# A change to a kernel

A Trainium2 kernel in raw Bass. Each change is traced through the code before it is run; then its result is given, and at the end why.

## The inputs

From the reference program:

~~~python
D_MODEL = 1024
BATCH = 1
SEQ = 512
DEPTH = 2
DEC_BATCH = 8
DEC_SEQ = 8
PAST_LEN = 4096
PAGE_SIZE = 128
N_META = 16
H_RET = 4
DK_RET = 128
DV_RET = 128
H_HGRN = 4
DK_HGRN = 128
DV_HGRN = 128
D_RET = H_RET * DV_RET
D_HGRN = H_HGRN * DV_HGRN
D_IN_AB = 2 * H_RET * DK_RET + 2 * D_RET + 2 * H_HGRN * DK_HGRN + 2 * D_HGRN
D_MIX_AB = D_RET + D_HGRN
RET_CHUNK = 128
HGRN_CHUNK = 16
ROPE_BASE = 10000.0
D_RNN = 1024
N_LRU_BLOCKS = 8
LRU_BLOCK = D_RNN // N_LRU_BLOCKS
CONV_W_LRU = 4
LRU_C = 8.0
D_FF = 2816
CONV_W_FFN = 3
LN_EPS = 1e-5
DEEPNORM_ALPHA = (2.0 * DEPTH) ** 0.25
DEEPNORM_BETA = (8.0 * DEPTH) ** -0.25
kernel_name = 'hybrid_retention_hgrn2_rglru_convffn_step'
~~~

The reference program's inputs, by name, type and shape:

~~~text
x_prompt: float32 [1, 512, 1024]
x_sample: float32 [8, 8, 1024]
state_ret: float32 [8, 4, 128, 128]
state_hgrn: float32 [8, 4, 128, 128]
state_rglru_h: float32 [8, 1024]
state_rglru_conv: float32 [8, 3, 1024]
state_ffn_conv: float32 [2, 8, 2, 2816]
meta_tokens: float32 [16, 1024]
w_in_ab: float32 [1024, 4096]
w_out_ab: float32 [1024, 1024]
hgrn_lb_logits: float32 [3, 512]
hgrn_norm_w: float32 [128]
w_in_c: float32 [1024, 2048]
conv_w_c: float32 [4, 1024]
conv_b_c: float32 [1024]
w_gate_a: float32 [8, 128, 128]
b_gate_a: float32 [1024]
w_gate_x: float32 [8, 128, 128]
b_gate_x: float32 [1024]
lru_lambda: float32 [1024]
w_out_c: float32 [1024, 1024]
ln_mix_g: float32 [2, 1024]
ln_mix_b: float32 [2, 1024]
ln_ffn_g: float32 [2, 1024]
ln_ffn_b: float32 [2, 1024]
w_ffn_up: float32 [2, 1024, 5632]
ffn_conv_w: float32 [2, 3, 2816]
ffn_conv_b: float32 [2, 2816]
w_ffn_down: float32 [2, 2816, 1024]
~~~

## The kernel

This version passes the check below. Parts that the changes do not touch are left out, as marked.

~~~python
from contextlib import ExitStack
import numpy as np
import concourse.bass as bass
from concourse import mybir
F32 = mybir.dt.float32
F32R = mybir.dt.float32r
BF16 = mybir.dt.bfloat16
I8 = mybir.dt.int8
ALU = mybir.AluOpType
ACT = mybir.ActivationFunctionType
P = 128
D = 1024
KT = D // P
META, SEQ, NB, NS = 16, 512, 8, 8
NP = META + SEQ
T = NP + NB * NS
HT = T // 2
BLK = NP // P
TAIL = T - BLK * P
TP = NP - BLK * P
HEADS = 4
PAST = 4096
DFF = 2816
FT = DFF // P
GROUPS = [6, 8, 8]
ALPHA = float((2.0 * 2) ** 0.25)
EPS = 1e-5
LRU_C = 8.0
LEVELS = [1, 2, 4, 8, 16, 32, 64]
CW = 4
FW = 3
LU = CW - 1 + NP + NB * (NS + CW - 1)
FU = FW - 1 + NP + NB * (NS + FW - 1)
SCRW = 620
PARTS = 4
U_OUTAB = PARTS * 2 * HEADS
U_FFN0 = U_OUTAB + KT
N_FFN = 2 * FT + KT * len(GROUPS)
U_RNN = U_FFN0 + N_FFN
U_OUTC = U_RNN + 2 * KT
U_FFN1 = U_OUTC + KT
U_ALL = U_FFN1 + N_FFN
def ffn_order():
    order, first = [], 0
    for g, n in enumerate(GROUPS):
        for j in range(first, first + n):
            order += [("u", j, g, first), ("v", j, g, first)]
        for m in range(KT):
            order.append(("d", m, g, first))
        first += n
# ... lines 51 to 56 stand in the diff
    order = [("r", 0), ("r", 1)]
    for m in range(2, KT, 2):
        order += [("r", m), ("r", m + 1), ("g", m - 2), ("g", m - 1)]
    return order + [("g", KT - 2), ("g", KT - 1)]
MIXER = mixer_order()
GATES_AFTER = {2: 0, 3: 1, 5: 2, 6: 3, 9: 4, 10: 5, 12: 6, 13: 7}
DECAY_AT = {4: 0, 7: 1, 11: 2, 14: 3}
ROOT_AT = {5: 0, 8: 1, 12: 2, 15: 3}
GATED_AT = {6: 0, 10: 1, 14: 2}
CONV_AT = {0: 0, 1: 1, 2: 2, 4: 3, 7: 4, 8: 5, 11: 6, 12: 7}
H_STAGES = ([("begin", -15), ("diagonal", -12)] + [(f"level{i}", -14 + 3 * i) for i in range(1, 3)] + [("values", -7)]
            + [(f"level{i}", -14 + 3 * i) for i in range(3, 8)]
            + [("keys", 9), ("states", 12), ("output", 14), ("sample", 17), ("moment", 17), ("steps", 18), ("norm", 27)])
R_STAGES = [("rope_k", -22), ("rope_q", -15), ("keys", -9), ("scores", -8), ("kept", -7), ("values", -5), ("states", -3),
            ("output", -1), ("sample", 1), ("mean", 1), ("moment", 3), ("steps", 3), ("norm", 5)]
R_LAST = {"sample": 0, "mean": 0, "moment": 2, "steps": 2, "norm": 4}
def schedule():
    at = {}
    for n in range(2 * HEADS):
        end = KT * PARTS * (n + 1)
        for name, slot in (H_STAGES if n % 2 == 0 else R_STAGES):
            if n == 2 * HEADS - 1 and name in R_LAST:
                slot = R_LAST[name]
            at.setdefault(divmod(end + slot, KT), []).append((name, n))
    for stages in at.values():
        stages.sort(key=lambda x: x[1])
    return at
def ahead(u, m):
    return [u + 2] if m < KT - 3 else {KT - 3: [u + 2, u + 3], KT - 2: [u + 3], KT - 1: []}[m]
def unit_tiles(u):
    for base in (U_FFN0, U_FFN1):
        if base <= u < base + N_FFN and FFN[u - base][0] == "d":
            return GROUPS[FFN[u - base][2]]
    return KT
def layout(names):
    at, out = 0, {}
    for name, w in names:
        out[name] = (at, w)
        at += w
    return out, at
CONST, NCONST = layout([
    ("ident", P), ("mean_d", P), ("mean_h", P), ("cos", T), ("sin", T),
    ("dmask", HEADS * (2 * P + TAIL)), ("wq", HEADS * (2 * P + TAIL)), ("wk", HEADS * 3), ("rdec", HEADS * 3),
    ("batch", NB), ("eps", 1), ("zero", 4),
])
PARAM, NPARAM = layout([
    ("ln_mix_g", 2 * KT), ("ln_mix_b", 2 * KT), ("ln_ffn_g", 2 * KT), ("ln_ffn_b", 2 * KT),
    ("conv_w_c", CW * KT), ("conv_b_c", KT), ("b_gate_a", KT), ("b_gate_x", KT), ("lru_lambda", KT),
    ("ffn_conv_w", 2 * FW * FT), ("ffn_conv_b", 2 * FT), ("lb", 3 * HEADS), ("norm_w", 1),
    ("h0", KT * NB), ("lconv0", KT * NB * (CW - 1)), ("fconv0", 2 * FT * NB * (FW - 1)),
])
SMALL, NSMALL = layout([
    ("h_p", KT), ("h_s", KT * NB), ("lc_p", KT * (CW - 1)), ("lc_s", KT * NB * (CW - 1)),
# ... lines 110 to 112 left out
EVEN, ODD = 0, 2 * P
# ... lines 114 to 116 left out
def constants():
# ... lines 118 to 124 left out
    half = P // 2
# ... lines 126 to 136 left out
    scale = P ** -0.5
    dm, wq, wk, dec = [], [], [], []
    for g in gamma:
        full = np.where(i[None, :] >= i[:, None], g ** np.maximum(i[None, :] - i[:, None], 0.0), 0.0) * scale
        part = np.zeros((P, TAIL))
        ok = (seq[None, :] == seq[:, None]) & (off[None, :] >= off[:, None])
        part[:TAIL] = np.where(ok, g ** np.maximum(off[None, :] - off[:, None], 0.0), 0.0) * scale
# ... lines 144 to 146 left out
        col[:, 0] = g ** (P - 1.0 - i) * scale
        col[:, 1] = g ** (i * 1.0) * scale
        col[:TAIL, 2] = g ** (length - 1.0 - off) * scale
# ... lines 150 to 170 left out
def trunk(nc, xT, xP, weights, gates, params, consts, tables, s_ret, s_hgrn, yT, ret_out, hgrn_out, small_out):
    with ExitStack() as ctx:
        def sb(name, shape, dt=F32):
            return ctx.enter_context(nc.sbuf_tensor(name, shape, dt))
        def sem(name):
            return ctx.enter_context(nc.semaphore(name))
# ... lines 177 to 185 left out
        Y = sb("Y", [P, KT, T])
        S = sb("S", [P, 13, SCRW])
# ... lines 188 to 192 left out
        C = sb("C", [P, NCONST])
        W = sb("W", [P, NPARAM])
        M = sb("M", [P, NMASK], I8)
        small = KV[:].rearrange("p a b -> p (a b)")[:, 0:NSMALL]
        lbc = sb("lbc", [P, 8 * HEADS])
        lam = sb("lam", [P, 7 * KT])
        GW = S0[:].rearrange("p a b c -> p (a b c)")
        PS = ctx.enter_context(nc.psum_tensor("PS", [P, 8, 512], F32))
        acc = [PS[:, 0:2, :], PS[:, 2:4, :]]
        SC = PS[:, 4:6, :].rearrange("p a b -> p (a b)")
        OT = PS[:, 6:8, :].rearrange("p a b -> p (a b)")
        side = [SC, OT]
        def const(name, a=0, b=None, rows=P):
            at, w = CONST[name]
            return C[0:rows, at + a:at + (w if b is None else b)]
        def par(name, i, n=1):
            at, _ = PARAM[name]
            return W[:, at + i:at + i + n]
        def out_small(name, i, n):
            at, _ = SMALL[name]
            return small[:, at + i:at + i + n]
        def halves(row):
            return row.rearrange("p (a b) -> p a b", a=2)
        def batches(row, b=NB):
            return row.rearrange("p (b s) -> p b s", b=b)
        w_raw = [sem(f"weights_loaded{i}") for i in range(RAWS)]
        w_first = [[sem(f"weights{i}_half{j}_loaded") for j in range(2)] for i in range(2)]
        w_first_hi, w_first_lo = sem("first_weights_hi"), sem("first_weights_lo")
        w_hi, w_lo = sem("weights_hi"), sem("weights_lo")
        full = [sem("acc0_full"), sem("acc1_full")]
        free = [sem("acc0_free"), sem("acc1_free")]
        loaded = sem("inputs_loaded")
        gw_loaded = sem("gate_weights_loaded")
        x_loaded = [sem(f"x{i}_loaded") for i in range(KT)]
        x_hi, x_lo = sem("x_hi_ready"), sem("x_lo_ready")
        vt_sb, vt_ps, v_ok = sem("values_in_sbuf"), sem("values_turned_in_psum"), sem("values_ready")
        st_in = [sem("even_states_loaded"), sem("odd_states_loaded")]
        st_out, st_new = sem("states_stored"), sem("states_stepped")
        act_s, dve_s, pool_s = sem("act_step"), sem("dve_step"), sem("pool_step")
        lb_a, lb_d = sem("bound_act"), sem("bound_dve")
        cleared = sem("scores_cleared")
        kw_ok = sem("kq_ready")
        kt_ps, kt_ok = sem("keys_turned_in_psum"), sem("keys_turned")
        vx_ok = sem("values_by_sample_ready")
        kk_ok = sem("level_keys_packed")
        z_ok, sc_ps, at_ok = sem("level_operands"), sem("scores_in_psum"), sem("scores_kept")
        ds_ps, dx_ps, sc_ok = sem("state_steps_in_psum"), sem("sample_steps_in_psum"), sem("states_ready")
        o_ps, o_sb, o_sq, st_ps, cen, rstd, mixn, mix_hi, mix_lo = (
            sem("o_in_psum"), sem("o_kept"), sem("o_squared"), sem("o_moments_in_psum"), sem("o_centred"),
            sem("o_rstd_ready"), sem("o_mixed"), sem("mixed_hi"), sem("mixed_lo"))
        u_sb, conv, gel, hmul, h_hi, h_lo = (sem("u_in_sbuf"), sem("conv_done"), sem("gelu_done"), sem("h_ready"),
                                             sem("h_hi_ready"), sem("h_lo_ready"))
# ... lines 245 to 250 stand in the diff
        xc_ok = sem("xc_ready")
        la, aa, w2, mult, hsc = sem("log_a_ready"), sem("a_ready"), sem("one_minus_a2_ready"), sem("sqrt_ready"), sem("h_scanned")
        gate_ps, gate_sb = sem("gates_in_psum"), sem("gates_in_sbuf")
        lam_a, half_b = sem("lambda_exp"), sem("half_biases_ready")
        y_out = sem("outputs_stored")
        block = ctx.enter_context(nc.Block())
        def steps(eng, chain):
            count = {}
            def done(ins, signal=None, value=None):
                s = chain if signal is None else signal
                count[id(s)] = count.get(id(s), 0) + 1
                ins.then_inc(s, 1)
                eng.wait_ge(s, value or count[id(s)])
            return done
        def slot_used(eng, u):
            eng.wait_ge(full[u % 2], u // 2 + 1)
        def weights_ready(eng, u):
            if u < 2:
                eng.wait_ge(w_first_lo, 3 + u)
            else:
                eng.wait_ge(w_lo, u - 1)
        def groups_done(half, m):
            groups = [g for rows in NORM_ROWS[0:half] for g in rows] + [g for g in NORM_ROWS[half] if g[0] <= m]
            return len(groups)
        def is_h(n):
            return n % 2 == 0
        def span(half):
            return slice(half * HT, half * HT + HT)
# ... lines 279 to 285 stand in the diff
            two = S[:, i:i + 2, :].rearrange("p a b -> p (a b)")[:, 0:2 * T]
            return two if j is None else two[:, j * T:(j + n) * T]
        def at_row(n):
            return HAT if is_h(n) else RAT
        def o_row(n):
            return HO if is_h(n) else RO
        def sq_row(n):
            return HSQ if is_h(n) else RSQ
        def odd(a):
            return ODD <= a < BLK * P
        def keys_row(n, a, b):
            return s(QR if odd(a) else KL, a, b) if is_h(n) else Y[:, R_K, a:b]
        def q_state(n, a, b):
            return s(KL if odd(a) else QR, a, b) if is_h(n) else Y[:, R_QS, a:b]
        def right_half(i, sz, a, b):
            return s(i, a, b).rearrange("p (n t w) -> p n t w", t=2, w=sz)[:, :, 1, :]
        def in_two(base, other, dims):
            return bass.AP(tensor=S, offset=base.offset,
                           ap=[list(base.ap[0]), [other.offset - base.offset, 2]] + dims)
        def by_place(row):
            return row.rearrange("p (e c w) -> p e c w", e=2, w=P)
        def by_place_of(col):
            return col.rearrange("p (e c w) -> p e c w", e=2, c=1).broadcast_to([P, 2, BLK // 2, P])
        @block.sync
        def _(sp):
            x_tiles = xP.rearrange("(k p) t -> p k t", p=P)
            half = KT * P // 2
            def first_weights(i, j):
                cols = slice(j * half, j * half + half)
                sp.dma_start(raw[:, i, cols], weights[i, :, cols]).then_inc(w_first[i][j], 16)
            def load_x(k):
                sp.dma_start(Y[:, k, :], x_tiles[:, k, :]).then_inc(x_loaded[k], 16)
            load_x(0)
            first_weights(0, 0)
            first_weights(1, 0)
            load_x(1)
            load_x(2)
            first_weights(0, 1)
            first_weights(1, 1)
            for k in range(3, KT):
                load_x(k)
            sp.dma_start(W[:], params).then_inc(loaded, 16)
            sp.dma_start(M[:], tables).then_inc(loaded, 16)
            sp.dma_start(C[:], consts).then_inc(loaded, 16)
            for u in range(RAWS, U_ALL):
                n = unit_tiles(u) * P
                weights_ready(sp, u - RAWS)
                sp.dma_start(raw[:, u % RAWS, 0:n], weights[u, :, 0:n]).then_inc(w_raw[u % RAWS], 16)
                if u == U_FFN0:
                    sp.wait_ge(st_out, 32 * 2 * HEADS)
                    sp.dma_start(GW, gates).then_inc(gw_loaded, 16)
            for half in range(2):
                for m in range(KT):
                    sp.wait_ge(ln_x, (3 * 2 + half) * KT + m + 1)
                    sp.dma_start(yT[m * P:m * P + P, span(half)], Y[:, m, span(half)]).then_inc(y_out, 16)
            sp.dma_start(small_out, small).then_inc(y_out, 16)
            sp.wait_ge(y_out, 16 * 2 * KT + 16)
        @block.gpsimd
        def _(pool):
            def load_states(n):
                src = (s_hgrn if is_h(n) else s_ret)[:, n // 2, :, :].rearrange("b d v -> d b v")
                pool.dma_start(S0[:, n % 2, :, :], src).then_inc(st_in[n % 2], 16)
            def store_states(n):
                pool.wait_ge(st_new, n + 1)
                dst = hgrn_out if is_h(n) else ret_out
                pool.dma_start(dst[1:1 + NB, n // 2, :, :].rearrange("b d v -> d b v"),
                               S0[:, n % 2, :, :]).then_inc(st_out, 16)
                pool.dma_start(dst[0, n // 2, :, :], Sc[:, BLK + 1, :]).then_inc(st_out, 16)
            def clear_scores():
                pool.memset(s(HAT), 0.0).then_inc(cleared, 1)
            clear_scores()
            load_states(0)
            load_states(1)
            for n in range(2 * HEADS):
                if is_h(n) and n + 2 < 2 * HEADS:
                    pool.wait_ge(o_ps, n + 1)
                    clear_scores()
                store_states(n)
                if n + 2 < 2 * HEADS:
                    pool.wait_ge(st_out, 32 * (n + 1))
                    load_states(n + 2)
            pool.wait_ge(st_out, 32 * 2 * HEADS)
            for ln in range(3):
                for half in range(2):
                    for m in range(KT):
# ... lines 371 to 376 stand in the diff
                pe.matmul(dst, wh, h, start=first, stop=False)
                pe.matmul(dst, wh, lo, start=False, stop=False)
                return pe.matmul(dst, wl, h, start=False, stop=last)
            def gemm(u, hi, lo, k_ready=None, k0=0, both=False, side=None, per=1):
                n = unit_tiles(u)
                for k in range(n):
                    if k_ready:
                        pe.wait_ge(k_ready, k0 + k // per + 1)
                    cols = slice(k * P, k * P + P)
                    for i in range(2 if both else 1):
                        a = acc[(u + i) % 2]
                        slot = (u + i) % SLOTS
                        if u == 0 and k % 4 == 0:
                            pe.wait_ge(w_first_lo, k // 2 + i + 1)
                        elif k == 0:
                            weights_ready(pe, u + i)
                        if k == 0 and u + i >= 2:
                            pe.wait_ge(free[(u + i) % 2], (u + i) // 2)
                        for half in range(2):
                            t = slice(half * HT, half * HT + HT)
                            mm = products(a[:, half, 0:HT], whi[:, slot, cols], wlo[:, slot, cols],
                                          hi[:, k, t], lo[:, k, t], k == 0, k == n - 1)
                        if k == n - 1:
                            mm.then_inc(full[(u + i) % 2], 1)
                    if side:
                        side(u, k)
                        if both:
                            side(u + 1, k)
            def half_product(u, half, k, hi, lo, signal=None):
                n = unit_tiles(u)
                cols = slice(k * P, k * P + P)
                if half == 0 and k == 0:
                    weights_ready(pe, u)
                    pe.wait_ge(free[u % 2], u // 2)
                mm = products(acc[u % 2][:, half, 0:HT], whi[:, u % SLOTS, cols], wlo[:, u % SLOTS, cols],
                              hi[:, k, span(half)], lo[:, k, span(half)], k == 0, k == n - 1)
                if k == n - 1 and half:
                    mm.then_inc(full[u % 2], 1)
                elif k == n - 1 and signal is not None:
                    mm.then_inc(signal, 1)
            def last_tiles(u, ln):
                n = unit_tiles(u)
                for half in range(2):
                    for i in range(2):
                        for k in range(n):
                            half_product(u + i, half, k, hhi, hlo, first_half)
                            if half and i == 0 and k == n // 2:
                                moments_of_first_half(ln)
                if ln == 3:
                    moments_of_second_half(ln)
            def first_tiles(u, ln):
                for half in range(2):
                    lags = LAGS if half == 0 else [0, 0]
                    for step in range(KT + max(lags)):
                        if step < KT:
                            pe.wait_ge(x_lo, KT * (1 + 2 * ln + half) + step + 1)
                        for i, lag in enumerate(lags):
# ... lines 434 to 463 left out
            def level(n, i):
# ... lines 465 to 468 left out
                bank, within = PS[:, 4 + i % 2, :], [[2 * sz, P // (2 * sz)], [1, sz]]
# ... lines 470 to 518 left out
            def mean_of(row):
                for half in range(2):
                    mm = pe.matmul(PS[:, 4 + half, 0:HT], const("mean_h"), s(row, half * HT, half * HT + HT),
# ... lines 522 to 547 left out
            def moments_of_first_half(ln):
                pe.wait_ge(sums, ln + 1)
                for i in range(2):
                    mm = pe.matmul(PS[:, 4 + 2 * i, 0:HT], const("mean_d"), s(Z0 + i, 0, HT), start=True, stop=True)
                mm.then_inc(ln_ps, 1)
            def moments_of_second_half(ln):
                rows = [(s(Z0), Y[:, KT - 2, :], Y[:, KT - 1, :]), (s(Z1), s(T0), s(T1))]
                pe.wait_ge(y_half, 4 * ln + 4)
                pe.wait_ge(sq_ok, (KT + 2) * ln + KT + 2)
                for i in range(2):
                    for j, row in enumerate(rows[i]):
                        mm = pe.matmul(PS[:, 5 + 2 * i, 0:HT], const("mean_d"), row[:, HT:T], start=j == 0, stop=j == 2)
                mm.then_inc(ln_ps, 1)
            def ffn(layer):
                ub = U_FFN0 if layer == 0 else U_FFN1
                for i, (kind, j, g, first) in enumerate(FFN):
# ... lines 564 to 567 left out
                    elif kind == "d":
                        gemm(ub + i, hhi, hlo, h_lo, FT * layer + first)
# ... lines 570 to 582 left out
            def gates(m):
# ... lines 584 to 586 left out
                for g in range(2):
                    for half in range(2):
                        mm = pe.matmul(PS[:, 4 + 2 * g + half, 0:HT], GW[:, g * D + m * P:g * D + m * P + P],
                                       Y[:, m, half * HT:half * HT + HT], start=True, stop=True)
# ... lines 591 to 603 left out
        def _(act):
# ... lines 605 to 607 left out
            def weights_hi(u):
# ... lines 609 to 614 left out
                act.activation(whi[:, u % SLOTS, 0:n], raw[:, u % RAWS, 0:n], ACT.Copy).then_inc(w_hi, 1)
            def first_hi(i, j):
# ... lines 617 to 619 left out
                act.activation(whi[:, i, cols], raw[:, i, cols], ACT.Copy).then_inc(w_first_hi, 1)
            def evac_head(n, part):
# ... lines 622 to 627 left out
                if part == 2:
                    if n:
                        act.wait_ge(vt_ps, n)
                    done(act.activation(halves(s(VT)), a[:, :, 0:HT], ACT.Copy), vt_sb)
                    act.sem_inc(f, 1)
                elif is_h(n):
                    if part == 0:
                        done(act.activation(halves(Y[:, R_F, :]), a[:, :, 0:HT], ACT.Tanh, scale=0.5), f, u // 2 + 1)
                    elif part == 1:
                        done(act.activation(halves(Y[:, R_HQ, :]), a[:, :, 0:HT], ACT.Copy), f, u // 2 + 1)
                    else:
                        done(act.activation(halves(Y[:, R_HG, :]), a[:, :, 0:HT], ACT.Silu), f, u // 2 + 1)
                elif part == 3:
                    done(act.activation(halves(Y[:, R_RG, :]), a[:, :, 0:HT], ACT.Silu), f, u // 2 + 1)
                else:
                    row, swapped = [(R_K, R_KS), (R_Q, R_QS)][part]
                    h = P // 2
                    done(act.activation(halves(Y[0:h, swapped, :]), a[h:P, :, 0:HT], ACT.Copy))
                    done(act.activation(halves(Y[h:P, swapped, :]), a[0:h, :, 0:HT], ACT.Copy))
                    done(act.activation(halves(Y[:, row, :]), a[:, :, 0:HT], ACT.Copy), f, u // 2 + 1)
            def values(n):
                act.wait_ge(vt_ps, n + 1)
                done(act.activation(V[:, n % 2, 0:BLK, :], OT[:, 0:BLK * P].rearrange("p (b d) -> p b d", b=BLK), ACT.Copy))
                done(act.activation(V[0:TAIL, n % 2, BLK, :], OT[0:TAIL, BLK * P:BLK * P + P], ACT.Copy), v_ok)
            def keys(n):
# ... lines 653 to 655 left out
                if is_h(n):
                    done(act.activation(kT[:, 0:BLK, :], src, ACT.Copy))
                    done(act.activation(kT[0:TAIL, BLK, :], tail, ACT.Copy), kt_ok)
                else:
                    h = n // 2
                    for e in range(2):
                        done(act.activation(kT[:, 2 * e:2 * e + 2, :], src[:, 2 * e:2 * e + 2, :], ACT.Identity,
                                            scale=const("wk", 3 * h + e, 3 * h + e + 1)))
                    done(act.activation(kT[0:TAIL, BLK, :], tail, ACT.Identity,
                                        scale=const("wk", 3 * h + 2, 3 * h + 3, TAIL)), kt_ok)
            def pack_keys(n, i):
                sz = LEVELS[i - 1]
                act.wait_ge(z_ok, 8 * (n // 2) + i)
                within = [[2 * sz, P // sz], [1, sz]]
                done(act.activation(in_two(s(KK), s(KK, sz), within), in_two(s(KL, EVEN), s(QR, ODD + sz), within),
                                    ACT.Copy), kk_ok)
            def output(n):
                act.wait_ge(o_ps, n + 1)
                done(act.activation(s(o_row(n)), OT[:, 0:T], ACT.Copy), o_sb)
                if is_h(n):
                    done(act.activation(s(HSQ), OT[:, 0:T], ACT.Square), o_sq)
            def centred(n):
                act.wait_ge(cen, n // 2 + 1)
                done(act.activation(s(RSQ), s(RO), ACT.Square), o_sq)
            def root(n):
                act.preload_act_table_set("natural_log_exp_and_others")
                act.wait_ge(st_ps, moment_count(n + 1))
                row = s(sq_row(n))
                done(act.activation(halves(row), PS[:, 4:6, 0:HT], ACT.Ln, bias=const("eps")))
                done(act.activation(row, row, ACT.Exp, scale=-0.5), rstd)
                act.preload_act_table_set("silu_and_others")
            def mixed(n):
                act.wait_ge(mixn, n + 1)
                done(act.activation(hhi[:, n, :], s(sq_row(n)), ACT.Copy), mix_hi)
                for k in {2 * HEADS - 2: (R_F, R_HQ, R_HG), 2 * HEADS - 1: (R_K, R_KS, R_Q, R_QS, R_RG)}.get(n, ()):
                    act.dma_start(Y[:, k, :], xT[k * P:k * P + P, :]).then_inc(x_loaded[k], 16)
            def head_side(u, k):
                for name, n in at_stage.get((u, k), []):
                    if name == "keys":
                        keys(n)
                    elif name == "begin":
                        pack_keys(n, 1)
                    elif name.startswith("level") and int(name[5:]) < len(LEVELS):
                        pack_keys(n, int(name[5:]) + 1)
                    elif name == "values":
                        values(n)
                    elif name == "output":
                        output(n)
                    elif name == "mean":
                        centred(n)
                    elif name == "moment":
                        root(n)
                    elif name == "norm":
                        mixed(n)
            def squares(u, m):
                act.wait_ge(free[u % 2], u // 2 + 1)
                done(act.activation(s(T0 + m % 2), Y[:, m, :], ACT.Square), sq_ok)
            def layer_norm(ln, u):
                which, layer = ("ffn" if ln % 2 else "mix"), ln // 2
                def square(m, half):
                    act.wait_ge(y_half, 4 * ln + 2 * half + (m - KT + 2) + 1)
                    done(act.activation(s(T0 + m % 2)[:, span(half)], Y[:, m, span(half)], ACT.Square), sq_ok)
# ... lines 718 to 732 stand in the diff
                            done(act.activation(y, y, ACT.Identity, scale=g, bias=b), ln_x)
                        else:
                            done(act.activation(y, y, ACT.Identity, bias=b), ln_x)
                    if ln < 3:
                        act.activation(xhi[:, first:first + n, span(half)], Y[:, first:first + n, span(half)],
                                       ACT.Copy).then_inc(x_hi, 1)
                act.preload_act_table_set("natural_log_exp_and_others")
                square(KT - 2, 0)
                square(KT - 1, 0)
                mean(0)
                root(0)
                shifted(0, 0)
                square(KT - 2, 1)
                shifted(0, 1)
                square(KT - 1, 1)
                shifted(0, 2)
                shifted(0, 3)
                mean(1)
                shifted(0, 4)
                root(1)
                for i in range(len(NORM_ROWS[1])):
                    shifted(1, i)
            def ffn(layer):
                ub = U_FFN0 if layer == 0 else U_FFN1
                act.wait_ge(pads, 2 * layer + 1)
                for i, (kind, j, g, first) in enumerate(FFN):
                    u = ub + i
                    if kind == "d" and g == len(GROUPS) - 1:
                        for v in ahead(u, j):
                            weights_hi(v)
                    else:
                        weights_hi(u + 2)
                    jj = layer * FT + j
                    if kind == "u":
                        wait_full(u)
                        if j >= 2:
                            act.wait_ge(conv, jj - 1)
                        a = acc[u % 2]
                        r = S[:, j % 2, 0:FU]
                        tail = r[:, FW - 1 + NP:FU].rearrange("p (b s) -> p b s", b=NB)
                        smp = a[:, 1, NP - HT:HT].rearrange("p (b s) -> p b s", b=NB)
                        hist = par("fconv0", jj * NB * (FW - 1), NB * (FW - 1))
                        done(act.activation(tail[:, :, 0:FW - 1], batches(hist), ACT.Copy))
                        done(act.activation(tail[:, :, FW - 1:], smp, ACT.Copy))
                        done(act.activation(r[:, FW - 1:FW - 1 + HT], a[:, 0, 0:HT], ACT.Copy))
                        done(act.activation(r[:, FW - 1 + HT:FW - 1 + NP], a[:, 1, 0:NP - HT], ACT.Copy), u_sb)
                        done(act.activation(out_small("fc_p", jj * (FW - 1), FW - 1),
                                            a[:, 1, NP - HT - FW + 1:NP - HT], ACT.Copy))
                        done(act.activation(batches(out_small("fc_s", jj * NB * (FW - 1), NB * (FW - 1))),
                                            smp[:, :, NS - FW + 1:], ACT.Copy), free[u % 2], u // 2 + 1)
                    elif kind == "v":
                        act.wait_ge(conv, jj + 1)
# ... lines 785 to 787 left out
                        done(act.activation(hhi[:, j - first, :], s(4 + j % 2), ACT.Copy), h_hi)
                    else:
                        if layer == 0 and g == 0 and j == 0:
                            done(act.activation(lam[:, 0:KT], par("lru_lambda", 0, KT), ACT.Abs))
                            done(act.activation(lam[:, 0:KT], lam[:, 0:KT], ACT.Exp, scale=-1.0), lam_a)
# ... lines 793 to 795 left out
            def split_x(k):
                act.wait_ge(x_loaded[k], 16)
                done(act.activation(xhi[:, k, :], Y[:, k, :], ACT.Copy), x_hi)
# ... lines 799 to 810 left out
            done(act.activation(lbc[:, 0:3 * HEADS], lbc[:, 0:3 * HEADS], ACT.Exp), lb_a)
# ... lines 812 to 834 left out
            def branch(u, m):
# ... lines 836 to 842 left out
                smp = a[:, 1, NP - HT:HT].rearrange("p (b s) -> p b s", b=NB)
                done(act.activation(tail[:, :, 0:n], batches(par("lconv0", m * NB * n, NB * n)), ACT.Copy))
                done(act.activation(tail[:, :, n:], smp, ACT.Copy))
                done(act.activation(r[:, n:n + HT], a[:, 0, 0:HT], ACT.Copy))
                done(act.activation(r[:, n + HT:n + NP], a[:, 1, 0:NP - HT], ACT.Copy), u_sb)
                done(act.activation(out_small("lc_p", m * n, n), a[:, 1, NP - HT - n:NP - HT], ACT.Copy))
                done(act.activation(batches(out_small("lc_s", m * NB * n, NB * n)), smp[:, :, NS - n:], ACT.Copy),
                     free[u % 2], u // 2 + 1)
            def gates_of(m):
                if m >= 2:
                    act.wait_ge(hsc, m // 2)
                for g in range(2):
                    act.wait_ge(gate_ps, 2 * m + g + 1)
                    done(act.activation(halves(pair((RP, IP)[g], m % 2)), PS[:, 4 + 2 * g:6 + 2 * g, 0:HT], ACT.Tanh,
                                        scale=0.5, bias=lam[:, (5 + g) * KT + m:(5 + g) * KT + m + 1]), gate_sb)
            def decay(p):
                act.wait_ge(la, p + 1)
                done(act.activation(pair(AP), pair(RP), ACT.Tanh, scale=-1.0))
                done(act.activation(pair(RP), pair(RP), ACT.Exp), aa)
            def root_of(p):
                act.wait_ge(w2, p + 1)
                done(act.activation(pair(AP), pair(AP), ACT.Sqrt, scale=0.25), mult)
            def gelu(u, m):
# ... lines 866 to 868 left out
                done(act.activation(halves(pair(GEL, m % 2)), acc[u % 2][:, :, 0:HT], ACT.Gelu_apprx_tanh),
                     free[u % 2], u // 2 + 1)
            def mix_high(p):
                act.wait_ge(hmul, p + 1)
                done(act.activation(hhi[:, 2 * p:2 * p + 2, :].rearrange("p a b -> p (a b)"), pair(GEL), ACT.Copy), r_hi)
            act.wait_ge(pads, 2)
            act.wait_ge(half_b, 1)
            for i, (kind, m) in enumerate(MIXER):
# ... lines 877 to 898 left out
        def _(dve):
# ... lines 900 to 905 left out
            def weights_lo(u):
# ... lines 907 to 910 left out
                tt(wlo[:, u % SLOTS, 0:n], raw[:, u % RAWS, 0:n], whi[:, u % SLOTS, 0:n].bitcast(F32),
                   ALU.subtract).then_inc(w_lo, 1)
            def first_lo(i, j):
# ... lines 914 to 916 left out
                tt(wlo[:, i, cols], raw[:, i, cols], whi[:, i, cols].bitcast(F32), ALU.subtract).then_inc(w_first_lo, 1)
# ... lines 918 to 929 left out
            def kept(n, i):
# ... lines 931 to 939 left out
                src = PS[:, 4 + i % 2, :]
# ... lines 941 to 1005 left out
            def centred(n):
                dve.wait_ge(st_ps, moment_count(n) + 1)
                done(tt(halves(s(RO)), halves(s(RO)), PS[:, 4:6, 0:HT], ALU.subtract), cen)
            def norm(n):
# ... lines 1010 to 1017 left out
                def backwards(row):
                    first = row[:, ODD + P - 1:ODD + P]
                    return bass.AP(tensor=first.tensor, offset=first.offset, ap=[list(first.ap[0]), [P, 2], [-1, P]])
# ... lines 1021 to 1027 left out
            def mixed(n):
                dve.wait_ge(mix_hi, n + 1)
                done(tt(hlo[:, n, :], s(sq_row(n)), hhi[:, n, :].bitcast(F32), ALU.subtract), mix_lo)
# ... lines 1031 to 1068 left out
            def add_square(ln, m, cols=slice(0, T)):
                dve.wait_ge(sq_ok, ln * (KT + 2) + m + 1)
                z, q = s(Z1)[:, cols], s(T0 + m % 2)[:, cols]
# ... lines 1072 to 1077 left out
            def add_tile(u, m, from_x, ln=None):
                if ln is not None and m == KT - 1:
                    return
                for v in [u + 2] if ln is None else ahead(u, m):
                    weights_lo(v)
                if ln is not None and m == KT - 2:
                    layer_norm(u, ln, from_x)
                    return
                a = acc[u % 2][:, :, 0:HT]
                y = halves(Y[:, m, :])
                if ln == 0:
                    dve.wait_ge(x_loaded[m], 32)
                elif from_x:
                    for r in (m, m + 1, m + 2) if m == KT - 3 and ln is not None else (m,):
                        x_again(r)
                wait_full(u)
                if from_x:
                    done(stt(y, y, ALPHA, a, ALU.mult, ALU.add), free[u % 2], u // 2 + 1)
                else:
                    done(tt(y, a, y, ALU.add), free[u % 2], u // 2 + 1)
                if ln is not None:
                    if m == 0:
                        done(dve.tensor_copy(s(Z0), Y[:, 0, :]))
                    else:
                        done(tt(s(Z0), s(Z0), Y[:, m, :], ALU.add))
                        add_square(ln, m - 1)
            def layer_norm(u, ln, from_x):
                which, layer = ("ffn" if ln % 2 else "mix"), ln // 2
                def add_half(i, half):
                    m = KT - 2 + i
                    if ln == 0:
                        dve.wait_ge(x_loaded[m], 32)
                    y, a = Y[:, m, span(half)], acc[(u + i) % 2][:, half, 0:HT]
                    if half:
                        wait_full(u + i)
                    else:
                        dve.wait_ge(first_half, 2 * ln + i + 1)
                    if from_x:
                        done(stt(y, y, ALPHA, a, ALU.mult, ALU.add), y_half)
                    else:
                        done(tt(y, a, y, ALU.add), y_half)
                    if half:
                        dve.sem_inc(free[(u + i) % 2], 1)
                    else:
                        z = s(Z0)[:, span(half)]
                        done(tt(z, z, y, ALU.add))
                        add_square(ln, m, span(half))
                def variance(half):
                    dve.wait_ge(mu_sq, 2 * ln + half + 1)
                    v = s(T1)[:, span(half)]
                    done(tt(v, PS[:, 6 + half, 0:HT], v, ALU.subtract), var)
                def over_rows(bank, n):
# ... lines 1130 to 1140 stand in the diff
                        done(tt(y, y, over_rows(6 + half, n), ALU.mult))
                        dve.sem_inc(ln_c, n)
                        return
                    for m in range(first, first + n):
                        y = Y[:, m, span(half)]
                        done(stt(y, y, par(f"ln_{which}_g", layer * KT + m), PS[:, 6 + half, 0:HT], ALU.mult, ALU.mult),
                             ln_c)
                add_square(ln, KT - 3)
                add_half(0, 0)
                add_half(1, 0)
                variance(0)
                centred(0, 0)
                add_half(0, 1)
                scaled(0, 0)
                centred(0, 1)
                scaled(0, 1)
                add_half(1, 1)
                centred(0, 2)
                scaled(0, 2)
                centred(0, 3)
                scaled(0, 3)
                centred(0, 4)
                scaled(0, 4)
                variance(1)
                centred(1, 0)
                for i in range(len(NORM_ROWS[1])):
                    if i:
                        centred(1, i)
                    scaled(1, i)
            def ffn(layer):
                ub = U_FFN0 if layer == 0 else U_FFN1
                hb = layer * FT
                for r in range(2):
                    done(dve.memset(S[:, r, 0:FW - 1], 0.0), pads if r else None)
                for i, (kind, j, g, first) in enumerate(FFN):
                    u = ub + i
                    jj = layer * FT + j
                    if kind == "u":
                        weights_lo(u + 2)
                        u_n = layer * (FT + KT) + j
                        dve.wait_ge(u_sb, u_n + 1)
                        r, y = S[:, j % 2, :], S[:, 2 + j % 2, 0:FU - FW + 1]
                        n = FU - FW + 1
                        done(ts(y, r[:, 0:n], par("ffn_conv_w", (layer * FW) * FT + j),
                                par("ffn_conv_b", layer * FT + j), ALU.mult, ALU.add))
                        for q in range(1, FW):
                            done(stt(y, r[:, q:q + n], par("ffn_conv_w", (layer * FW + q) * FT + j), y,
                                     ALU.mult, ALU.add), conv if q == FW - 1 else None)
                    elif kind == "v":
                        weights_lo(u + 2)
                        dve.wait_ge(gel, jj + 1)
                        wait_full(u)
                        a = acc[u % 2]
                        y, ht = S[:, 2 + j % 2, :], S[:, 4 + j % 2, :]
                        done(tt(ht[:, 0:HT], a[:, 0, 0:HT], y[:, 0:HT], ALU.mult))
                        done(tt(ht[:, HT:NP], a[:, 1, 0:NP - HT], y[:, HT:NP], ALU.mult))
                        yt = y[:, NP + FW - 1:FU].rearrange("p (b s) -> p b s", b=NB)[:, :, 0:NS]
                        done(tt(batches(ht[:, NP:T]), a[:, 1, NP - HT:HT].rearrange("p (b s) -> p b s", b=NB), yt,
                                ALU.mult), free[u % 2], u // 2 + 1)
                        dve.wait_ge(h_hi, hb + j + 1)
                        done(tt(hlo[:, j - first, :], s(4 + j % 2), hhi[:, j - first, :].bitcast(F32), ALU.subtract), h_lo)
# ... lines 1202 to 1205 left out
            def lambda_rows():
# ... lines 1207 to 1219 left out
                done(tt(lam[:, KT:2 * KT], lam[:, KT:2 * KT], lam[:, 0:KT], ALU.subtract))
                done(ts(lam[:, KT:2 * KT], lam[:, KT:2 * KT], 0.5 * LRU_C, None, ALU.mult))
                done(ts(lam[:, 5 * KT:7 * KT], par("b_gate_a", 0, 2 * KT), 0.5, None, ALU.mult), half_b)
            def split_x(k):
                dve.wait_ge(x_hi, k + 1)
                done(tt(xlo[:, k, :], Y[:, k, :], xhi[:, k, :].bitcast(F32), ALU.subtract), x_lo)
# ... lines 1226 to 1240 left out
            for r in range(3):
                done(tt(lbc[:, r * H4:r * H4 + H4], lg[:, r * H4:r * H4 + H4], mx, ALU.subtract), lb_d if r == 2 else None)
# ... lines 1243 to 1286 left out
            first = slice(NP, T, NS)
# ... lines 1288 to 1292 left out
            def recurrence(p):
                h0 = par("h0", 2 * p * NB, 2 * NB).rearrange("p (a b) -> p a b", a=2)
                done(tt(t8, by_row(RP)[:, :, first], h0, ALU.mult))
                done(dve.memset(by_row(RP)[:, :, first], 0.0))
# ... lines 1297 to 1299 left out
                done(tt(by_row(IP)[:, :, first], by_row(IP)[:, :, first], t8, ALU.add))
# ... lines 1301 to 1304 left out
            def gated(p):
                for m in (2 * p, 2 * p + 1):
                    free_of(U_RNN + MIXER.index(("g", m)))
                done(tt(pair(GEL), pair(SCAN), pair(GEL), ALU.mult), hmul)
            def mix_low(p):
                dve.wait_ge(r_hi, p + 1)
                two = slice(2 * p, 2 * p + 2)
                done(tt(hlo[:, two, :].rearrange("p a b -> p (a b)"), pair(GEL),
                        hhi[:, two, :].rearrange("p a b -> p (a b)").bitcast(F32), ALU.subtract), r_lo)
# ... lines 1314 to 1344 left out
def weight_stream(i):
# ... lines 1346 to 1355 left out
    def ffn(layer):
        up, down = tile_units(i["w_ffn_up"][layer]), i["w_ffn_down"][layer]
        first = 0
        for n in GROUPS:
            for j in range(first, first + n):
# ... lines 1361 to 1363 left out
            d[:, :, 0:n * P] = tile_units(down[first * P:(first + n) * P])
            out.append(d)
            first += n
# ... lines 1367 to 1419 left out
~~~

## The check

Each version is built for the chip and then run in the instruction-level simulator with its race detector on. The run must end, and the outputs must be finite and agree with the reference within bounds. A version can fail by a data race, a semaphore race, a deadlock, NaN or inf, wrong values, a read of memory that it has not written, or a refusal by the build. The simulator fills memory that was never written with NaN and refuses most reads of bytes that still belong to an earlier tile.

## Change 1, to the kernel above

~~~diff
--- before.py
+++ after.py
@@ -51,6 +51,7 @@
     return order
 LAGS = [0, 3]
 NORM_ROWS = 2 * [[(0, 1), (1, 2), (3, 2), (5, 2), (7, 1)]]
+POOL_ROWS = (5, 6)
 N_GROUPS = sum(len(rows) for rows in NORM_ROWS)
 FFN = ffn_order()
 def mixer_order():
@@ -245,6 +246,7 @@
         sq_ok, sums, ln_ps, var, ln_r, ln_c, ln_x = (
             sem("y_squared"), sem("y_sums_ready"), sem("ln_moments_in_psum"), sem("ln_var_ready"),
             sem("ln_rstd_ready"), sem("ln_centred"), sem("ln_output"))
+        mu_copied, r_copied, pool_row = sem("ln_mean_copied"), sem("ln_root_copied"), sem("ln_row_by_gpsimd")
         first_half, y_half, mu_sq = sem("last_tile_first_half_full"), sem("last_tile_half_added"), sem("ln_mean_squared")
         pads = sem("pads_ready")
         r_hi, r_lo = sem("recurrent_rows_hi"), sem("recurrent_rows_lo")
@@ -279,7 +281,7 @@
         R_F, R_HQ, R_HG = 0, 1, 2
         R_K, R_KS, R_Q, R_QS, R_RG = 3, 4, 5, 6, 7
         KL, QR, G, HAT, HO, HSQ, VT, RAT, RO, RSQ, KK = range(11)
-        (T0, T1, Z0, Z1) = (0, 1, 7, 8)
+        (T0, T1, Z0, Z1, MU, RSTD) = (0, 1, 7, 8, 9, 10)
         def s(i, a=0, b=T):
             return S[:, i, a:b]
         def pair(i, j=None, n=1):
@@ -371,6 +373,17 @@
                         pool.wait_ge(x_hi, KT + ln * N_GROUPS + groups_done(half, m))
                         pool.tensor_tensor(xlo[:, m, span(half)], Y[:, m, span(half)],
                                            xhi[:, m, span(half)].bitcast(F32), ALU.subtract).then_inc(x_lo, 1)
+            for half in range(2):
+                for j, m in enumerate(POOL_ROWS):
+                    y = Y[:, m, span(half)]
+                    if j == 0:
+                        pool.wait_ge(ln_ps, 2 * 3 + half + 1)
+                        pool.wait_ge(mu_copied, half + 1)
+                    pool.tensor_tensor(y, y, s(MU)[:, span(half)], ALU.subtract).then_inc(pool_row, 1)
+                    pool.wait_ge(pool_row, 2 * (len(POOL_ROWS) * half + j) + 1)
+                    if j == 0:
+                        pool.wait_ge(r_copied, half + 1)
+                    pool.tensor_tensor(y, y, s(RSTD)[:, span(half)], ALU.mult).then_inc(pool_row, 1)
         @block.tensor
         def _(pe):
             def products(dst, wh, wl, h, lo, first, last):
@@ -718,15 +731,23 @@
                 def mean(half):
                     act.wait_ge(ln_ps, 2 * ln + half + 1)
                     done(act.activation(s(T1)[:, span(half)], PS[:, 4 + half, 0:HT], ACT.Square), mu_sq)
+                    if ln == 3:
+                        act.activation(s(MU)[:, span(half)], PS[:, 4 + half, 0:HT], ACT.Copy).then_inc(mu_copied, 1)
                 def root(half):
                     act.wait_ge(var, 2 * ln + half + 1)
                     v = s(T1)[:, span(half)]
                     done(act.activation(v, v, ACT.Ln, bias=const("eps")))
                     done(act.activation(PS[:, 6 + half, 0:HT], v, ACT.Exp, scale=-0.5), ln_r)
+                    if ln == 3:
+                        act.activation(s(RSTD)[:, span(half)], PS[:, 6 + half, 0:HT], ACT.Copy).then_inc(r_copied, 1)
                 def shifted(half, i):
                     first, n = NORM_ROWS[half][i]
                     for m in range(first, first + n):
-                        act.wait_ge(ln_c, (2 * ln + half) * KT + m + 1)
+                        if ln == 3 and m in POOL_ROWS:
+                            act.wait_ge(pool_row, 2 * (len(POOL_ROWS) * half + POOL_ROWS.index(m)) + 2)
+                        else:
+                            by_gpsimd = ln == 3 and len([r for r in POOL_ROWS if r < m]) + half * len(POOL_ROWS)
+                            act.wait_ge(ln_c, (2 * ln + half) * KT + m + 1 - by_gpsimd)
                         y, b = Y[:, m, span(half)], par(f"ln_{which}_b", layer * KT + m)
                         if ln == 3:
                             g = par(f"ln_{which}_g", layer * KT + m)
@@ -1130,11 +1151,15 @@
                     return PS[:, bank:bank + 1, 0:HT].broadcast_to([P, n, HT])
                 def centred(half, i):
                     first, n = NORM_ROWS[half][i]
+                    if ln == 3 and first in POOL_ROWS:
+                        return
                     y = Y[:, first:first + n, span(half)]
                     dve.wait_ge(ln_ps, 2 * ln + half + 1)
                     done(tt(y, y, over_rows(4 + half, n), ALU.subtract))
                 def scaled(half, i):
                     first, n = NORM_ROWS[half][i]
+                    if ln == 3 and first in POOL_ROWS:
+                        return
                     dve.wait_ge(ln_r, 2 * ln + half + 1)
                     if ln == 3:
                         y = Y[:, first:first + n, span(half)]
~~~

### Trace

1. Hunks in order.
   - `POOL_ROWS = (5, 6)` names two Y rows.
   - Three semaphores are added: `mu_copied`, `r_copied`, `pool_row`.
   - `MU, RSTD` name rows 9 and 10 of `S`.
   - GpSimd gains a loop: subtract, then multiply, on `Y[:, 5..6, span(half)]`.
   - ScalarE `mean` and `root` each gain a Copy for `ln == 3`, from PSUM bank `4 + half` to MU and from bank `6 + half` to RSTD.
   - `shifted` waits on `pool_row`, or on a reduced `ln_c`.
   - VectorE `centred` and `scaled` return early for the group that starts at row 5.

2. Row coverage. `NORM_ROWS` holds (0,1),(1,2),(3,2),(5,2),(7,1) for each half. The test `first in POOL_ROWS` is true only for (5,2), so VectorE drops exactly rows 5 and 6, which GpSimd takes. No row is done twice or missed.

3. Does the reduced `ln_c` count match? Before `ln == 3` the count is 6*8 = 48.
   - Half 0 adds 1+2+2+1 = 6, reaching 54. Row 0 waits for 49; row 7 waits for 48+8-2 = 54.
   - Half 1 runs from 54 to 60. Row 0 waits for 56+1-2 = 55; row 4 for 56+5-2 = 59; row 7 for 56+8-4 = 60.
   - For `ln < 3`, `by_gpsimd` is False and subtracts 0.

   The counts agree.

4. `pool_row`. In half 0, row 5's subtract brings 1 and is waited for at 1; its multiply brings 2. Row 6 brings 3, waited for at 3, then 4. Half 1 runs 5 to 8. ScalarE waits for 2, 4, 6 and 8. Could row 6's subtract supply the 2 before row 5's multiply ends? The Trainium skill's GPSIMD page has every core take instructions in turn and an instruction complete when all eight are done, so the multiply's increment comes first. The subtract-to-multiply dependency has its own semaphore wait, which that page requires across cores.

5. Y hazards. Row 5 is written by `add_tile`, and row 6 by `add_half(0, half)`. For half 0, GpSimd waits for `ln_ps` 7, which PE raises after `sums` 4; the line that raises `sums` is left out. `mu_copied` 1 follows both first-half squares in ScalarE's order. For half 1, PE reads `Y[:, KT - 2, :]`, which is row 6, over `HT:T`. GpSimd waits for `ln_ps` 8, raised by the last of those matmuls. While GpSimd works on row 6 columns 0:296, `add_half(0, 1)` writes columns 296:592, which are disjoint. The output DMA waits for `ln_x`, still one per row. These accesses close.

6. Rows 9 and 10. `S` has 13 rows of 620, and each copy covers 296 columns of its half. FFN lines use rows 0 to 5, LN uses 0, 1, 7 and 8. Earlier users of 9 and 10 lie in the heads and the recurrence, before the FFN 1 products that ScalarE has already consumed. GpSimd waits for `mu_copied` and `r_copied` per half before reading. Its operands are all SBUF float32, so its lack of a PSUM port is respected.

7. Deadlock? ScalarE issues `mean(0)` and `root(0)` before `shifted(0, 3)`, and `mean(1)` and `root(1)` before half 1's shifts. GpSimd needs only those and PE. VectorE never waits directly on a GpSimd semaphore in this LN. No cycle appears.

8. The new PSUM reads. In `mean`, the Square of bank `4 + half` raises `mu_sq`, and only then does the new Copy read the same bank, signalling `mu_copied`. On VectorE, `variance(0)` waits for `mu_sq` 7 and reads bank 6; then `centred(0, 0)` waits for `ln_ps` 7 and reads bank 4. Which line orders `centred(0, 0)` after the Copy? `mu_copied` is waited for only by GpSimd, and `mu_sq` predates the Copy. Nothing orders them. Previously, the Square was ScalarE's only read of that bank in this phase and `mu_sq` closed it.

9. The same question for RSTD. `root(1)` writes bank 7 with Exp and signals `ln_r` 8. ScalarE then starts the Copy from bank 7 after its own wait. VectorE, done with `centred(1, 0)`, waits in `scaled(1, 0)` for that same `ln_r` 8 and then reads `over_rows(7, 1)`. One increment releases both engines onto bank 7. Both read 296 columns on all four quadrants, so overlap is the expected case here. `r_copied` is again waited for only by GpSimd. In half 0, `centred(0, 0)` and `add_half(0, 1)` come before `scaled(0, 0)` and may hide the overlap, but no semaphore guarantees it.

10. Are two reads harmless? No bytes change, so as a plain memory hazard they would be. The Trainium skill's PSUM page, however, says ScalarE-read against VectorE-read on one bank and quadrant does collide, raises `PSUM_COLLISION`, and mostly returns wrong data; it asks for a semaphore guard per bank and quadrant. In the printed LN code the earlier accesses kept engines apart: halves in different banks, with `mu_sq` and `ln_r` between ScalarE and VectorE.

11. Weighing. Counts, Y ordering, scratch rows and GpSimd legality all close. What stays open is a same-bank read by ScalarE and VectorE in banks 4 to 7, most directly bank 7 after `ln_r` 8. The forecast is a bank conflict reported as a data race. The doubt is that both accesses are reads; a detector that ignores read pairs would let the version through with right values.

Verdict before the run: it fails with a data race (chance of passing: 42 in 100).

### Result

The version failed with a data race.

~~~text
PsumBankConflict: PSUM bank conflict (core 0): DVE READ(PS) and the earlier Activation READ(PS) both use PSUM bank 4, partitions 0-31, and nothing orders them: the earlier instruction is Activation instruction #949 and engine DVE is only synchronized with Activation instructions through #948.
Prior Instruction I-14063 : ACT Activation wait:S[ln_mean_squared]>=7 out=[dt.float32@S_set+5580:[[8060, 128], [1, 296]]] in=[dt.float32@PS_set+2048:[[4096, 128], [1, 296]], 0, 1, 0] func=ActivationFunctionType.Copy  update:S[ln_mean_copied]++1
Current Instruction I-17118 : DVE TensorTensor wait:S[ln_moments_in_psum]>=7 out=[dt.float32@Y_set:[[4736, 128], [1, 296]]] in=[dt.float32@Y_set:[[4736, 128], [1, 296]], dt.float32@PS_set+2048:[[4096, 128], [1, 296]]] op=AluOpType.subtract  update:S[dve_step]++1
~~~

## Why change 1 failed

Another version passed the same check. Against the failing version:

~~~diff
--- before.py
+++ after.py
@@ -739,7 +739,7 @@
                     done(act.activation(v, v, ACT.Ln, bias=const("eps")))
                     done(act.activation(PS[:, 6 + half, 0:HT], v, ACT.Exp, scale=-0.5), ln_r)
                     if ln == 3:
-                        act.activation(s(RSTD)[:, span(half)], PS[:, 6 + half, 0:HT], ACT.Copy).then_inc(r_copied, 1)
+                        act.activation(s(RSTD)[:, span(half)], v, ACT.Exp, scale=-0.5).then_inc(r_copied, 1)
                 def shifted(half, i):
                     first, n = NORM_ROWS[half][i]
                     for m in range(first, first + n):
@@ -1155,6 +1155,8 @@
                         return
                     y = Y[:, first:first + n, span(half)]
                     dve.wait_ge(ln_ps, 2 * ln + half + 1)
+                    if ln == 3:
+                        dve.wait_ge(mu_copied, half + 1)
                     done(tt(y, y, over_rows(4 + half, n), ALU.subtract))
                 def scaled(half, i):
                     first, n = NORM_ROWS[half][i]
~~~

For `ln == 3`, `mean(half)` issues the Square of bank `4 + half`, which signals `mu_sq`. It then issues a second read of the same bank, the Copy into MU, which signals only `mu_copied`. VectorE runs `variance(0)`, released by `ln_mean_squared` at 7. It then runs `centred(0, 0)`, which waits `ln_moments_in_psum` >= 7 and reads bank 4.

VectorE therefore knows ScalarE only through the Square, #948. The Copy, #949, is I-14063, and nothing orders it against I-17118. Only GpSimd waits for `mu_copied`. Before the change, the Square was ScalarE's last read of that bank in the phase, and `mu_sq` covered it.

The deciding rule is in the message and on the Trainium skill's PSUM page: ScalarE and VectorE may not use one bank and quadrant unordered, reads included.

Hunk 2, `dve.wait_ge(mu_copied, half + 1)`, orders every `centred` read after the Copy. Hunk 1 removes the sibling conflict in banks 6 and 7 by computing RSTD with a second Exp from `v` in SBUF, so ScalarE no longer reads those banks. Both are cures.

The skill page reports error 1004 and mostly wrong read data for overlapping ScalarE and VectorE reads, so a run on the chip would be harmed whenever the two overlap. How often they do here was not run.

The trace in hindsight. Step 8 decided it: it asked what orders `centred(0, 0)` after the Copy and found that `mu_sq` predates it, exactly the pair in the message. The `ln_c` waits of 49, 54, 55, 59 and 60 and the `pool_row` waits of 2, 4, 6 and 8 recount.

The result settles the doubt in steps 10 and 11: the checker does object to two reads. Step 9's bank 7 conflict is real by the code but was not the one reported; the passing version lacks it. Its "overlap is the expected case" is a timing estimate, not run. Step 6 partly rests on left-out lines for the recurrence's rows, and step 5 leaves the raise of `sums` unseen.

To carry over. When a change adds a second read of a PSUM bank after the instruction whose semaphore released another engine onto that bank, check that the other engine waits for the new read too, even if both only read.
